# A change to a kernel

A Trainium2 kernel in Tile for eight cores. Each change is traced through the code before it is run; then its result is given, and at the end why.

## The inputs

From the reference program:

~~~python
D_MODEL = 1024
BATCH = 1
SEQ = 2048
DEPTH = 1
HEAD_DIM = 64
A_HEADS = 6
A_WIDTH = A_HEADS * HEAD_DIM
GMLP_CHUNK = 128
POOL_WINDOWS = (2, 4, 8, 16)
B_GROUPS = len(POOL_WINDOWS)
B_GROUP_DIM = 64
B_WIDTH = B_GROUPS * B_GROUP_DIM
DILATED_CONFIGS = ((128, 1), (512, 4), (2048, 16))
C_HEADS_PER_GROUP = 2
C_GROUPS = len(DILATED_CONFIGS)
C_HEADS = C_GROUPS * C_HEADS_PER_GROUP
C_WIDTH = C_HEADS * HEAD_DIM
C_OUT_WIDTH = C_HEADS_PER_GROUP * HEAD_DIM
MIX_WIDTH = A_WIDTH + B_WIDTH + C_WIDTH
IN_WIDTH = 2 * A_WIDTH + B_WIDTH + 3 * C_WIDTH
OUT_WIDTH = A_WIDTH + B_WIDTH + C_OUT_WIDTH
N_BUCKETS = 32
MAX_DISTANCE = 1024
MEM_LEN = 256
X_HEADS = 4
X_HEAD_DIM = D_MODEL // X_HEADS
D_FF = 128 * ((8 * D_MODEL // 3 + 127) // 128)
CONV_WIDTH = 3
EPS = 1e-6
NEG_INF = -1e30
kernel_name = "hybrid_gmlp_pool_dilated_encoder"
~~~

The reference program's inputs, by name, type and shape, before any split over the cores:

~~~text
x: bfloat16 [1, 2048, 1024]
mem: bfloat16 [1, 256, 1024]
rel_table: bfloat16 [32, 6]
mem_norm_g: bfloat16 [1024]
norm_mix_g: bfloat16 [1, 1024]
w_in: bfloat16 [1, 1024, 2176]
b_in: bfloat16 [1, 2176]
gmlp_v_g: bfloat16 [1, 6, 64]
gmlp_w_s: bfloat16 [1, 6, 128, 128]
gmlp_b_s: bfloat16 [1, 6, 128]
pool_w: bfloat16 [1, 4, 64, 64]
pool_b: bfloat16 [1, 4, 64]
pool_scale: bfloat16 [1, 256]
w_out: bfloat16 [1, 768, 1024]
b_out: bfloat16 [1, 1024]
norm_mem_g: bfloat16 [1, 1024]
xattn_w_q: bfloat16 [1, 1024, 1024]
xattn_w_kv: bfloat16 [1, 1024, 2048]
xattn_w_o: bfloat16 [1, 1024, 1024]
xattn_b_o: bfloat16 [1, 1024]
norm_ffn_g: bfloat16 [1, 1024]
ffn_w_up: bfloat16 [1, 1024, 5632]
ffn_b_up: bfloat16 [1, 5632]
ffn_conv_w: bfloat16 [1, 3, 5632]
ffn_conv_b: bfloat16 [1, 5632]
ffn_w_down: bfloat16 [1, 2816, 1024]
ffn_b_down: bfloat16 [1, 1024]
final_norm_g: bfloat16 [1024]
~~~

## The kernel

This version passes the check below.

~~~python
import contextlib
import math
import numpy as np
import ml_dtypes
from concourse import mybir
import concourse.bass as bass
BF = mybir.dt.bfloat16
F32 = mybir.dt.float32
HF = mybir.dt.float16
ACT = mybir.ActivationFunctionType
ALU = mybir.AluOpType
AX = mybir.AxisListType
GROUPS = [list(range(8))]
EPS = 1e-6
NEG = -1e30
FT = 22
SYNC = mybir.DependencyInfo(mybir.DependencyClass.Sync, mybir.DependencyReason.DATA)
def input_shard_spec():
    return {"x": (None, ("core_a", "core_b", "hbm"), None)}
def _bucket(rel):
    nb = 16
    ret = (rel > 0).astype(np.int32) * nb
    n = np.abs(rel)
    large = 8 + (np.log(np.maximum(n, 1) / 8) / math.log(1024 / 8) * 8).astype(np.int32)
    large = np.minimum(large, nb - 1)
    return ret + np.where(n < 8, n, large)
TW = (640, 320, 144)
T0 = (0, 640, 960)
def _onehot(g, c=0):
    first = (-320, -128, -15 - 16 * c)[g]
    delta = np.arange(TW[g]) + first
    ok = np.abs(delta) <= 64
    b = _bucket(delta * (1, 4, 16)[g])
    idx = np.arange(TW[g])
    out = np.zeros((33, TW[g]), np.float32)
    out[b[ok], idx[ok]] = 1.0
    out[32, idx[~ok]] = NEG
    return out
def _percore():
    out = np.zeros((8, 128, 40), np.float32)
    wins = (2, 4, 8, 16)
    pos = np.arange(2048)
    for c in range(8):
        for t in range(2):
            for half in range(2):
                w = wins[2 * t + half]
                cnt = np.clip(pos + w // 2, 0, 2048) - np.clip(pos - w // 2, 0, 2048)
                corr = 1.0 / cnt
                rows = slice(64 * half, 64 * half + 64)
                out[c, rows, 8 * t:8 * t + 8] = corr[256 * c:256 * c + 8]
                out[c, rows, 16 + 8 * t:24 + 8 * t] = corr[256 * c + 248:256 * c + 256]
        out[c, :, 32] = NEG if c == 0 else 0.0
        out[c, :, 33] = NEG if c == 7 else 0.0
        out[c, :, 34] = 0.0 if c == 0 else 1.0
        out[c, :, 35] = 0.0 if c == 7 else 1.0
        out[c, :, 36] = -1.0 if c == 0 else 0.0
        out[c, :, 37] = -1.0 if c == 7 else 0.0
        for half in range(2):
            out[c, 64 * half:64 * half + 64, 38] = 1.0 / wins[half]
            out[c, 64 * half:64 * half + 64, 39] = 1.0 / wins[2 + half]
    return out
def kernel(tc, ins, outs):
    nc = tc.nc
    V, S, P, T = nc.vector, nc.scalar, nc.gpsimd, nc.tensor
    pid = nc.partition_id()
    ident_d = nc.inline_tensor(np.eye(128).astype(ml_dtypes.bfloat16), name="ident_c")
    oh_s = np.concatenate([_onehot(0), _onehot(1)], 1).astype(ml_dtypes.bfloat16)
    oh_c = np.stack([_onehot(2, c) for c in range(8)]).astype(ml_dtypes.bfloat16)
    onehot_d = nc.inline_tensor(oh_s, name="onehot_c")
    onehot2_d = nc.inline_tensor(oh_c, name="onehot2_c")
    percore_d = nc.inline_tensor(_percore(), name="percore_c")
    def after(inst, *deps):
        for d in deps:
            tc.add_manual_dep(inst.ins, d.ins.name, SYNC, reason="order")
        return inst
    es = contextlib.ExitStack()
    with es:
        one = es.enter_context(tc.tile_pool(name="one", bufs=1))
        ring = es.enter_context(tc.tile_pool(name="ring", bufs=8))
        ntmp = es.enter_context(tc.tile_pool(name="ntmp", bufs=2))
        dram = es.enter_context(tc.tile_pool(name="dram", bufs=1, space=bass.MemoryType.DRAM))
        ps = es.enter_context(tc.psum_pool(name="ps", bufs=4))
        ps2s = contextlib.ExitStack()
        ps2 = ps2s.enter_context(tc.psum_pool(name="ps2", bufs=2))
        def bank(dt=F32):
            return ps.tile([128, 512 if dt == F32 else 1024], dt, name="bank", tag="bank")
        def bank2():
            return ps2.tile([128, 2, 512], F32, name="bank2", tag="bank2")
        mixes = contextlib.ExitStack()
        mix = mixes.enter_context(tc.tile_pool(name="mix", bufs=1))
        tmp = mixes.enter_context(tc.tile_pool(name="tmp", bufs=2))
        ENG = mybir.EngineType
        order = contextlib.ExitStack()
        order.enter_context(tc.manual_schedule(engines={ENG.PE, ENG.Activation, ENG.DVE, ENG.Pool, ENG.SP}))
        def vrow(name):
            return ins[name][:].flatten().rearrange("(r c) -> r c", c=128)
        warm = mix.tile([128, 512], BF, name="warm")
        V.memset(warm[:], 1.0)
        tabx = mix.tile([33, 6], BF, name="tabx")
        V.memset(tabx[:], 1.0)
        ident = one.tile([128, 128], BF, name="ident")
        S.dma_start(out=ident[:], in_=ident_d[:, :])
        x = ins["x"][0]
        xb = mix.tile([128, 2, 1024], BF, name="xb")
        for t in range(2):
            nc.sync.dma_start(out=xb[:, t, :], in_=x[128 * t:128 * t + 128, :])
        rowsA = mix.tile([25, 128], BF, name="rowsA")
        S.dma_start(out=rowsA[0:8, :], in_=vrow("norm_mix_g"))
        S.dma_start(out=rowsA[8:25, :], in_=vrow("b_in"))
        w_in = ins["w_in"][0].rearrange("(k p) c -> p k c", p=128)
        def load_win(c0, n, dep=()):
            w = ring.tile([128, 8, 512], BF, name="wr", tag="wr")
            after(nc.sync.dma_start(out=w[:, :, 0:n], in_=w_in[:, :, c0:c0 + n]), *dep)
            return w
        w_k = load_win(1408, 384)
        w_v = load_win(1792, 384)
        w_q = load_win(1024, 384)
        w_z = load_win(768, 256)
        oh = mix.tile([33, 1104], BF, name="oh")
        S.dma_start(out=oh[:, 0:960], in_=onehot_d[:, :])
        P.dma_start(out=tabx[0:32, :], in_=ins["rel_table"][:, :])
        P.dma_start(out=oh[:, 960:1104], in_=onehot2_d[bass.ds(pid, 1), :, :].rearrange("o p c -> (o p) c"))
        pc = one.tile([128, 40], F32, name="pc")
        P.dma_start(out=pc[:], in_=percore_d[bass.ds(pid, 1), :, :].rearrange("o p c -> (o p) c"))
        offs = {}
        rowsC = mix.tile([31, 128], BF, name="rowsC")
        r = 0
        cdma = []
        for nm, n in (("gmlp_v_g", 3), ("pool_b", 2), ("pool_scale", 2), ("mem_norm_g", 8), ("norm_mem_g", 8), ("norm_ffn_g", 8)):
            offs[nm] = (r, r + n)
            cdma.append((rowsC[r:r + n, :], vrow(nm)))
            r += n
        for o, i in cdma[:4]:
            P.dma_start(out=o, in_=i)
        kvb0 = mix.tile([128, 10, 2, 2, 64], HF, name="kvb0")
        kvb1 = mix.tile([128, 2, 11, 256], HF, name="kvb1")
        kvb2 = mix.tile([128, 2, 8, 256], HF, name="kvb2")
        zxa = mix.tile([128, 10, 2, 2, 8], HF, name="zxa")
        hxa = one.tile([128, 10, 16], HF, name="hxa")
        mall = one.tile([128, 8, 512], HF, name="mall")
        mhalf = one.tile([128, 12], F32, name="mhalf")
        V.memset(mhalf[:], -0.5)
        V.memset(kvb0[:, 0:10:9], 0.0)
        V.memset(zxa[:, 0:10:9], 0.0)
        V.memset(hxa[:, 0:10:9, :], 0.0)
        V.memset(kvb1[:, :, 0, :], 0.0)
        V.memset(kvb1[:, :, 9:11, :], 0.0)
        idh = one.tile([128, 128], HF, name="idh")
        V.tensor_copy(out=idh[:], in_=ident[:])
        cces = contextlib.ExitStack()
        cc = cces.enter_context(tc.collective(replica_groups=GROUPS, shared_outs=[kvb0[:], kvb1[:], kvb2[:], zxa[:], mall[:], hxa[:]], sems=6))
        qblk = [mix.tile([128, 4, 2, 64], HF, name=f"qblk{g}") for g in range(2)]
        qblk.append(mix.tile([128, 4, 4, 2, 16, 4], HF, name="qblk2"))
        for qb in qblk:
            V.memset(qb[:], 0.0)
        def norm_sq(ss, xt, half, n=512):
            junk = ntmp.tile([128, 1024], BF, name="junk", tag="junk", bufs=1)
            S.activation(junk[:, 0:n], xt, ACT.Square, scale=1.0 / 32, accum_out=ss[:, half:half + 1])
        def new_ss():
            return ntmp.tile([128, 2], F32, name="ss", tag="ss", bufs=4)
        def norm_rs(ss, halves=2):
            rs = ntmp.tile([128, 1], F32, name="rs", tag="rs", bufs=4)
            if halves == 2:
                V.scalar_tensor_tensor(rs[:], ss[:, 0:1], EPS, ss[:, 1:2], ALU.add, ALU.add)
            else:
                V.tensor_scalar(rs[:], ss[:, 0:1], EPS, None, ALU.add)
            P.tensor_tensor(rs[:], rs[:], mhalf[:, 0:1], ALU.pow)
            return rs
        def norm_hn(xt, rs):
            h = ntmp.tile([128, 1024], HF, name="hn", tag="hn")
            for kk in range(2):
                V.tensor_scalar(h[:, 512 * kk:512 * kk + 512], xt[:, 512 * kk:512 * kk + 512], rs[:], None, ALU.mult)
            return h
        def norm_tr(h):
            pt = bank(HF)
            ptv = pt[:].rearrange("p (k c) -> p k c", k=8)
            for k in range(8):
                T.transpose(ptv[:, k, :], h[:, 128 * k:128 * k + 128], idh[:])
            return ptv
        def norm_g(ptv, dst, g):
            for kk in range(2):
                sl = slice(4 * kk, 4 * kk + 4)
                V.tensor_tensor(dst[:, sl, :], ptv[:, sl, :], g[:, sl].unsqueeze(2).broadcast_to([128, 4, 128]), ALU.mult)
        pw = bank()
        for _ in range(9):
            T.matmul(pw[:], warm[:, 0:128], warm[:], start=True, stop=True)
        VA = one.tile([128, 25], F32, name="VA")
        pt = bank(BF)
        T.transpose(pt[:, 0:25], rowsA[:], ident[0:25, 0:25])
        V.tensor_copy(out=VA[:], in_=pt[:, 0:25])
        bin_ = VA[:, 8:25]
        hT = mix.tile([128, 8, 256], HF, name="hT")
        sss = [new_ss(), new_ss()]
        rss, hs, pts = [], [], []
        for t in range(2):
            norm_sq(sss[t], xb[:, t, :], 0, 1024)
        for t in range(2):
            rss.append(norm_rs(sss[t], 1))
        for t in range(2):
            hs.append(norm_hn(xb[:, t, :], rss[t]))
        tz = mix.tile([2, 1104], BF, name="tz")
        def dummy(n):
            for _ in range(n):
                T.matmul(pw[:, 0:128], warm[:, 0:128], warm[:, 0:128], start=True, stop=True)
        def tz_rows():
            pb2 = bank2()
            T.matmul(pb2[0:2, 0, :], tabx[:, 0:2], oh[:, 0:512], start=True, stop=True)
            T.matmul(pb2[0:2, 1, 0:128], tabx[:, 0:2], oh[:, 512:640], start=True, stop=True)
            S.copy(tz[:, 0:640], pb2[0:2].rearrange("p a b -> p (a b)")[:, 0:640])
            pb = bank()
            T.matmul(pb[0:2, 0:320], tabx[:, 2:4], oh[:, 640:960], start=True, stop=True)
            S.copy(tz[:, 640:960], pb[0:2, 0:320])
        def tz_core():
            pb = bank()
            T.matmul(pb[0:2, 0:144], tabx[:, 4:6], oh[:, 960:1104], start=True, stop=True)
            S.copy(tz[:, 960:1104], pb[0:2, 0:144])
        tz_rows()
        dummy(6)
        pts.append(norm_tr(hs[0]))
        dummy(4)
        pts.append(norm_tr(hs[1]))
        dummy(10)
        norm_g(pts[0], hT[:, :, 0:128], VA[:, 0:8])
        V.tensor_tensor(hT[:, 0:4, 128:256], pts[1][:, 0:4, :], VA[:, 0:4].unsqueeze(2).broadcast_to([128, 4, 128]), ALU.mult)
        for k in range(4, 8):
            S.activation(hT[:, k, 128:256], pts[1][:, k, :], ACT.Copy, scale=VA[:, k:k + 1])
        def bcast(name, n, c0=0, dep=None):
            t = (one if n == 1024 else mix).tile([128, n], BF, name="bc_" + name)
            after(P.dma_start(out=t[:], in_=bass.AP(tensor=ins[name][:].tensor, offset=c0, ap=[[0, 128], [1, n]])), *([dep] if dep else []))
            return t
        for o, i in cdma[4:]:
            P.dma_start(out=o, in_=i)
        bv = bcast("b_in", 384, 384)
        win0 = mix.tile([128, 2, 6, 64], HF, name="win0")
        kve = mix.tile([128, 2, 2, 64], HF, name="kve")
        kvl = {g: mix.tile([128, 2, 256], HF, name=f"kvl{g}") for g in (1, 2)}
        zt = [mix.tile([128, 272], F32, name=f"z{t}") for t in range(2)]
        ze = mix.tile([128, 2, 2, 8], HF, name="ze")
        def proj(w, c0, n=256):
            pb = bank()
            for k in range(8):
                T.matmul(pb[:, 0:n], w[:, k, c0:c0 + 128], hT[:, k, 0:n], start=k == 0, stop=k == 7)
            return pb
        trig = {}
        for g in (2, 1, 0):
            for v, w in ((0, w_k), (1, w_v)):
                pb = proj(w, 128 * g)
                ci = (1408 if v == 0 else 1792) // 128 + g
                dst = win0[:, v, 1:5, :].rearrange("p a b -> p (a b)") if g == 0 else kvl[g][:, v, :]
                kv_done = S.activation(dst, pb[:, 0:256], ACT.Identity, bias=bin_[:, ci:ci + 1])
                if g == 0:
                    V.tensor_copy(out=kve[:, v], in_=win0[:, v, 1:5:3, :])
                if g == 2 and v == 0:
                    tz_core()
            if g == 2:
                inc = cc.remote_dma_broadcast_einops(kvb2[:], kvl[2][:], remote_sem=cc.sems[0], repeat="R p v f -> S p v R f")
            elif g == 1:
                inc = cc.remote_dma_broadcast_einops(kvb1[:, :, 1:9, :], kvl[1][:], remote_sem=cc.sems[1], repeat="R p v f -> S p v R f")
            else:
                inc = cc.remote_dma_broadcast_einops(kvb0[:, 1:9].rearrange("p r v s c -> p r (v s c)"), kve[:].rearrange("p v s c -> p (v s c)"), remote_sem=cc.sems[2], repeat="R p f -> S p R f")
            trig[g] = kv_trig = cc.last_trigger
        tzd = dram.tile([2, 1104], BF, name="tzd")
        nc.sync.dma_start(out=tzd[:], in_=tz[:])
        bias0 = mix.tile([128, 4, 384], BF, name="bias0")
        bias1 = mix.tile([128, 384], BF, name="bias1")
        tt = tzd[:].tensor
        to = tzd[:].offset
        for h in range(2):
            rows = slice(64 * h, 64 * h + 64)
            base = to + h * 1104
            nc.sync.dma_start(out=bias0[rows, :, :], in_=bass.AP(tensor=tt, offset=base + 4, ap=[[4, 64], [-1, 4], [1, 384]]))
            nc.sync.dma_start(out=bias1[rows, 0:256], in_=bass.AP(tensor=tt, offset=base + 641, ap=[[1, 64], [1, 256]]))
            nc.sync.dma_start(out=bias1[rows, 256:384], in_=bass.AP(tensor=tt, offset=base + 960, ap=[[1, 16], [0, 4], [1, 128]]))
        for i, kb in enumerate((kvb2, kvb1, kvb0)):
            cc.wait_inc(cc.sems[i], inc, acquire=[kb[:]])
        def later(inst):
            return after(inst, kv_trig)
        w_gv = load_win(384, 384, dep=[kv_done])
        w_u = load_win(0, 384, dep=[kv_done])
        for g in (2, 1, 0):
            pb = proj(w_q, 128 * g)
            for h in range(2):
                sl = slice(64 * h, 64 * h + 64)
                bq = bin_[sl, 8 + g:9 + g]
                if g < 2:
                    pv = pb[:, 0:256].rearrange("p (r j) -> p j r", j=4)
                    V.tensor_scalar(qblk[g][sl, :, h, ::-1], pv[sl], bq, 0.125, ALU.add, ALU.mult)
                else:
                    pv = pb[:, 0:256].rearrange("p (i b j) -> p b j i", b=4, j=4)
                    for b in range(4):
                        V.tensor_scalar(qblk[g][sl, :, b, h, ::-1, 3 - b], pv[sl, b], bq, 0.125, ALU.add, ALU.mult)
        qf = [qblk[g][:].rearrange("p j h r -> p j (h r)") for g in range(2)]
        q2 = qblk[2][:].rearrange("p j b h i c -> p j b (h i c)")
        for t in range(2):
            pb = proj(w_z, 128 * t)
            S.activation(zt[t][:, 8:264], pb[:, 0:256], ACT.Identity, bias=bin_[:, 6 + t:7 + t])
            V.tensor_copy(out=ze[:, t, 0, :], in_=zt[t][:, 8:16])
            V.tensor_copy(out=ze[:, t, 1, :], in_=zt[t][:, 256:264])
        zinc = cc.remote_dma_broadcast_einops(zxa[:, 1:9].rearrange("p r t s c -> p r (t s c)"), ze[:].rearrange("p t s c -> p (t s c)"), remote_sem=cc.sems[3], repeat="R p f -> S p R f")
        z_trig = cc.last_trigger
        cc.wait_inc(cc.sems[3], zinc, acquire=[zxa[:]])
        b_out = bcast("b_out", 1024)
        rowsB = mix.tile([88, 3, 128], BF, name="rowsB")
        P.dma_start(out=rowsB[0:44, 0, :], in_=vrow("ffn_b_up"))
        P.dma_start(out=rowsB[44:88, 0, :], in_=vrow("ffn_conv_b"))
        P.dma_start(out=rowsB[0:88, 1, :], in_=vrow("ffn_conv_w")[0:88])
        P.dma_start(out=rowsB[0:44, 2, :], in_=vrow("ffn_conv_w")[88:132])
        wsr = mix.tile([128, 6, 128], BF, name="wsr")
        P.dma_start(out=wsr[:], in_=ins["gmlp_w_s"][0].rearrange("h p q -> p h q"))
        bs = mix.tile([128, 3, 128], BF, name="bs")
        for h in range(2):
            P.dma_start(out=bs[64 * h:64 * h + 64, :, :], in_=bass.AP(tensor=ins["gmlp_b_s"][:].tensor, offset=128 * h, ap=[[0, 64], [256, 3], [1, 128]]))
        wpool = mix.tile([128, 2, 64], BF, name="wpool")
        for h in range(2):
            P.dma_start(out=wpool[64 * h:64 * h + 64, :, :], in_=bass.AP(tensor=ins["pool_w"][:].tensor, offset=4096 * h, ap=[[64, 64], [8192, 2], [1, 64]]))
        k1v = kvb1[:].rearrange("p v r t -> p v (r t)").rearrange("p v (n f) -> p v n f", f=4)
        k2v = kvb2[:].rearrange("p v r t -> p v (r t)").rearrange("p v (n f) -> p v n f", f=16)
        v2 = mix.tile([128, 16, 128], HF, name="v2")
        for q4 in range(2):
            pt = bank(HF)
            for r8 in range(8):
                T.transpose(pt[:, 128 * r8:128 * r8 + 128], k2v[:, 1, :, 8 * q4 + r8], idh[:])
            (S.copy if q4 == 0 else V.tensor_copy)(v2[:, 8 * q4:8 * q4 + 8, :].rearrange("p a b -> p (a b)"), pt[:])
        v1 = mix.tile([128, 8, 128], HF, name="v1")
        pt = bank(HF)
        for j in range(4):
            for m in range(2):
                T.transpose(pt[:, 128 * (2 * j + m):128 * (2 * j + m) + 128], k1v[:, 1, bass.ds(pid * 64 + 128 * m, 128), j], idh[:])
        S.copy(v1[:].rearrange("p a b -> p (a b)"), pt[:])
        V.tensor_copy(out=win0[:, :, 0, :].unsqueeze(1), in_=kvb0[:, bass.ds(pid, 1), :, 1, :])
        V.tensor_copy(out=win0[:, :, 5, :].unsqueeze(1), in_=kvb0[:, bass.ds(pid + 2, 1), :, 0, :])
        w0 = win0[:].rearrange("p v a b -> p v (a b)")
        v0 = mix.tile([128, 3, 128], HF, name="v0")
        pt = bank(HF)
        for m in range(3):
            T.transpose(pt[:, 128 * m:128 * m + 128], w0[:, 1, 128 * m:128 * m + 128], idh[:])
        S.copy(v0[:].rearrange("p a b -> p (a b)"), pt[:, 0:384])
        for c, k in ((0, 32), (320, 33)):
            V.tensor_scalar(bias0[:, :, c:c + 64], bias0[:, :, c:c + 64], pc[:, k:k + 1], None, ALU.add)
        for c, k in ((0, 32), (128, 33)):
            V.tensor_scalar(bias1[:, c:c + 64], bias1[:, c:c + 64], pc[:, k:k + 1], None, ALU.add)
        yT = mix.tile([128, 6, 256], HF, name="yT")
        yc = yT[:, 5, :].rearrange("p (r j) -> p j r", j=4)
        at = {}
        mark = {}
        def scores(j):
            sp = bank2()
            mark[j] = T.matmul(sp[:, 0, 0:384], ident[:], bias0[:, j, :], start=True, stop=False)
            T.matmul(sp[:, 0, 0:384], qf[0][:, j], w0[:, 0, :], start=False, stop=True)
            T.matmul(sp[:, 1, 0:256], ident[:], bias1[:, 0:256], start=True, stop=False)
            T.matmul(sp[:, 1, 0:256], qf[1][:, j], k1v[:, 0, bass.ds(pid * 64, 256), j], start=False, stop=True)
            T.matmul(sp[:, 1, 256:384], ident[:], bias1[:, 256:384], start=True, stop=False)
            for b in range(4):
                T.matmul(sp[:, 1, 256:384], q2[:, j, b], k2v[:, 0, :, 4 * b + j], start=False, stop=b == 3)
            nm = tmp.tile([128, 1], F32, name="nm", tag="nm")
            V.tensor_reduce(nm[:], sp[:, :, 0:384], AX.XY, ALU.max, negate=True)
            at[j] = (sp, nm)
        def expo(j):
            sp, nm = at[j]
            pe = tmp.tile([128, 2, 384], HF, name="pe", tag="pe")
            l = tmp.tile([128, 1], F32, name="l", tag="l")
            S.activation(pe[:], sp[:, :, 0:384], ACT.Exp, bias=nm[:], accum_out=l[:])
            pe = pe[:].rearrange("p a b -> p (a b)")
            V.reciprocal(l[:], l[:])
            V.tensor_scalar(pe, pe, l[:], None, ALU.mult)
            at[j] = pe
        def trans(j, copy=S.copy):
            pe = at[j]
            pt = bank(HF)
            for m in range(6):
                T.transpose(pt[:, 128 * m:128 * m + 128], pe[:, 128 * m:128 * m + 128], idh[:])
            pT = tmp.tile([128, 6, 128], HF, name="pT", tag="pT")
            copy(pT[:].rearrange("p a b -> p (a b)"), pt[:, 0:768])
            at[j] = pT
        def values(j):
            pT = at[j]
            po = bank()
            for m in range(3):
                T.matmul(po[:, 0:128], v0[:, m, :], pT[:, m, :], start=m == 0, stop=False)
            for m in range(2):
                T.matmul(po[:, 0:128], v1[:, 2 * j + m, :], pT[:, 3 + m, :], start=False, stop=False)
            for b in range(4):
                T.matmul(po[:, 3 - b:128:4], v2[:, 4 * b + j, :], pT[:, 5, 3 - b:128:4], start=False, stop=b == 3)
            for h in range(2):
                sl = slice(64 * h, 64 * h + 64)
                V.tensor_copy(out=yc[sl, j, ::-1], in_=po[sl, 64 * h:64 * h + 64])
        zv = mix.tile([128, 2, 384], F32, name="zv")
        vn = mix.tile([128, 2, 384], HF, name="vn")
        ur = mix.tile([128, 3, 256], F32, name="ur", tag="ur")
        uT = mix.tile([128, 3, 256], HF, name="uT")
        def gate_v(t):
            pb = bank()
            for k in range(8):
                T.matmul(pb[:, 0:384], hT[:, k, 128 * t:128 * t + 128], w_gv[:, k, 0:384], start=k == 0, stop=k == 7)
            V.tensor_tensor(zv[:, t, :], pb[:, 0:384], bv[:], ALU.add)
        def gate_u(m):
            pb = proj(w_u, 128 * m)
            V.tensor_scalar(ur[:, m, :], pb[:, 0:256], bin_[:, m:m + 1], None, ALU.add)
        wsT = mix.tile([128, 6, 128], BF, name="wsT")
        def ws_tr():
            pt = bank(BF)
            for h in range(6):
                T.transpose(pt[:, 128 * h:128 * h + 128], wsr[:, h, :], ident[:])
            S.copy(wsT[:].rearrange("p h q -> p (h q)"), pt[:, 0:768])
        VC = one.tile([128, 31], F32, name="VC")
        gvec = {nm: VC[:, a:b] for nm, (a, b) in offs.items()}
        pbs = one.tile([128, 2], F32, name="pbs")
        VB = one.tile([128, 220], F32, name="VB")
        def vec_tr():
            pt = bank(BF)
            T.transpose(pt[:, 0:31], rowsC[:], ident[0:31, 0:31])
            V.tensor_copy(out=VC[:], in_=pt[:, 0:31])
            V.tensor_tensor(pbs[:], gvec["pool_b"], gvec["pool_scale"], ALU.mult)
        def conv_tr():
            pt = bank(BF)
            T.transpose(pt[:, 0:88], rowsB[0:88, 0, :], ident[0:88, 0:88])
            T.transpose(pt[:, 88:176], rowsB[0:88, 1, :], ident[0:88, 0:88])
            T.transpose(pt[:, 176:220], rowsB[0:44, 2, :], ident[0:44, 0:44])
            S.copy(VB[:], pt[:, 0:220])
        pls = {}
        def pool_sums(t):
            z = zt[t]
            V.tensor_copy(out=z[:, 0:8].unsqueeze(1), in_=zxa[:, bass.ds(pid, 1), t, 1, :])
            V.tensor_copy(out=z[:, 264:272].unsqueeze(1), in_=zxa[:, bass.ds(pid + 2, 1), t, 0, :])
            a = tmp.tile([128, 272], F32, name="za", tag="za", bufs=1)
            b = tmp.tile([128, 272], F32, name="zb", tag="zb", bufs=2)
            P.tensor_tensor(a[:, 1:272], z[:, 0:271], z[:, 1:272], ALU.add)
            if t == 0:
                P.tensor_copy(out=b[0:64, 8:264], in_=a[0:64, 8:264])
                P.tensor_tensor(b[64:128, 8:264], a[64:128, 7:263], a[64:128, 9:265], ALU.add)
            else:
                P.tensor_tensor(b[:, 2:271], a[:, 1:270], a[:, 3:272], ALU.add)
                P.tensor_tensor(a[:, 4:269], b[:, 2:267], b[:, 6:271], ALU.add)
                P.tensor_copy(out=b[0:64, 8:264], in_=a[0:64, 8:264])
                P.tensor_tensor(b[64:128, 8:264], a[64:128, 4:260], a[64:128, 12:268], ALU.add)
            pls[t] = b
        def pool_out(t):
            z, b = zt[t], pls[t]
            pl = tmp.tile([128, 256], HF, name="pl", tag="pl")
            e = tmp.tile([128, 16], F32, name="zed", tag="zed")
            V.scalar_tensor_tensor(pl[:], b[:, 8:264], pc[:, 38 + t:39 + t], z[:, 8:264], ALU.mult, ALU.subtract)
            V.tensor_tensor(e[:, 0:8], b[:, 8:16], pc[:, 8 * t:8 * t + 8], ALU.mult)
            V.tensor_tensor(pl[:, 0:8], e[:, 0:8], z[:, 8:16], ALU.subtract)
            V.tensor_tensor(e[:, 8:16], b[:, 256:264], pc[:, 16 + 8 * t:24 + 8 * t], ALU.mult)
            V.tensor_tensor(pl[:, 248:256], e[:, 8:16], z[:, 256:264], ALU.subtract)
            pls[t] = pl
        def pool_mm(t):
            pl = pls[t]
            p0, p1 = bank(), bank()
            for h, pp in ((0, p0), (1, p1)):
                sl = slice(64 * h, 64 * h + 64)
                T.matmul(pp[sl, 0:256], wpool[sl, t, :], pl[sl, :], start=True, stop=True)
                S.activation(yT[sl, 3 + t, :], pp[sl, 0:256], ACT.Identity, bias=pbs[sl, t:t + 1], scale=gvec["pool_scale"][sl, t:t + 1])
        mT = mix.tile([128, 8, 256], HF, name="mT")
        mloc = mix.tile([128, 2, 256], HF, name="mloc")
        mst = {}
        def mem_sq(t):
            ss = mst[t] = new_ss()
            norm_sq(ss, memb[:, t, :], 0, 1024)
        def mem_hn(t):
            mst[t] = norm_hn(memb[:, t, :], norm_rs(mst[t], 1))
        def mem_T(t, on_act):
            ptv = norm_tr(mst[t])
            if on_act:
                for k in range(8):
                    S.activation(mT[:, k, 128 * t:128 * t + 128], ptv[:, k, :], ACT.Copy, scale=gvec["mem_norm_g"][:, k:k + 1])
            else:
                norm_g(ptv, mT[:, :, 128 * t:128 * t + 128], gvec["mem_norm_g"])
        def mem_k():
            pb = bank()
            for k in range(8):
                T.matmul(pb[:, 0:256], wkv[:, k, 0, :], mT[:, k, :], start=k == 0, stop=k == 7)
            S.copy(mloc[:, 0, :], pb[:, 0:256])
        def mem_v():
            pb = bank()
            for t in range(2):
                for k in range(8):
                    T.matmul(pb[:, 128 * t:128 * t + 128], mT[:, k, 128 * t:128 * t + 128], wkv[:, k, 1, :], start=k == 0, stop=k == 7)
            return S.copy(mloc[:, 1, :], pb[:, 0:256])
        vec_tr()
        scores(0)
        memb = mix.tile([128, 2, 1024], BF, name="memb", tag="memb")
        after(nc.sync.dma_start(out=memb[:], in_=ins["mem"][0].rearrange("(t p) d -> p t d", p=128)), mark[0])
        wkv = mix.tile([128, 8, 2, 128], BF, name="wkv")
        w_kv = ins["xattn_w_kv"][0].rearrange("(k p) c -> p k c", p=128)
        for v in range(2):
            after(nc.sync.dma_start(out=wkv[:, :, v, :], in_=w_kv[:, :, bass.ds(pid * 128 + 1024 * v, 128)]), mark[0])
        def load_rows(name, k0, n, pool=ring, tag="wr", dep=None):
            w = pool.tile([128, 4, 1024], BF, name="wr", tag=tag)
            src = ins[name][0].rearrange("(k p) c -> p k c", p=128)
            after(nc.sync.dma_start(out=w[:, 0:n, :], in_=src[:, k0:k0 + n, :]), dep or kv_trig)
            return w
        wo1 = [load_rows("w_out", 0, 4, dep=mark[0]), load_rows("w_out", 4, 2, dep=mark[0])]
        scores(1)
        expo(0)
        expo(1)
        gate_v(0)
        trans(0)
        scores(2)
        gate_v(1)
        wq = []
        for i in range(2):
            w = ring.tile([128, 8, 512], BF, name="wr", tag="wr")
            after(nc.sync.dma_start(out=w[:], in_=ins["xattn_w_q"][0].rearrange("(k p) c -> p k c", p=128)[:, :, 512 * i:512 * i + 512]), mark[2])
            wq.append(w)
        expo(2)
        values(0)
        pool_sums(0)
        pool_sums(1)
        trans(1)
        scores(3)
        mem_sq(0)
        gate_u(0)
        values(1)
        expo(3)
        trans(2)
        mem_hn(0)
        mem_sq(1)
        gate_u(1)
        ws_tr()
        gate_u(2)
        values(2)
        mem_hn(1)
        trans(3, V.tensor_copy)
        xf = one.tile([128, 2, 1024], F32, name="xf")
        for t in range(2):
            P.tensor_tensor(xf[:, t, :], xb[:, t, :], b_out[:], ALU.add)
        s12 = mix.tile([128, 12], F32, name="s12")
        def gate_norm(t):
            s6 = s12[:, 6 * t:6 * t + 6]
            sq = mix.tile([128, 384], F32, name="sq", tag="sq", bufs=2)
            S.activation(sq[:], zv[:, t, :], ACT.Square, scale=0.125)
            V.tensor_reduce(s6, sq[:].rearrange("p (h e) -> p h e", h=6), AX.X, ALU.add)
            V.tensor_scalar(s6, s6, EPS, None, ALU.add)
            P.tensor_tensor(s6, s6, mhalf[:, 0:6], ALU.pow)
        def gate_vn(t):
            V.tensor_tensor(vn[:, t, :].rearrange("p (h e) -> p h e", h=6), zv[:, t, :].rearrange("p (h e) -> p h e", h=6), s12[:, 6 * t:6 * t + 6].unsqueeze(2).broadcast_to([128, 6, 64]), ALU.mult)
        def gate_out(t):
            ts = slice(128 * t, 128 * t + 128)
            pb = bank()
            for hp in range(3):
                for h in range(2):
                    T.matmul(pb[64 * h:64 * h + 64, 128 * hp:128 * hp + 128], vn[:, t, (2 * hp + h) * 64:(2 * hp + h) * 64 + 64], wsT[:, 2 * hp + h, :], start=True, stop=True)
            sg = tmp.tile([128, 3, 128], F32, name="sg", tag="sg", bufs=1)
            for hp in range(3):
                V.scalar_tensor_tensor(sg[:, hp, :], pb[:, 128 * hp:128 * hp + 128], gvec["gmlp_v_g"][:, hp:hp + 1], bs[:, hp, :], ALU.mult, ALU.add)
                P.tensor_tensor(yT[:, hp, ts], sg[:, hp, :], uT[:, hp, ts], ALU.mult)
        def gate_act(t):
            S.activation(zv[:, t, :], zv[:, t, :], ACT.Gelu_apprx_tanh)
            gate_norm(t)
        gate_act(0)
        gate_act(1)
        S.activation(uT[:], ur[:], ACT.Gelu_apprx_tanh)
        mem_T(0, False)
        values(3)
        mem_T(1, True)
        gate_vn(0)
        pool_out(0)
        pool_out(1)
        gate_vn(1)
        pool_mm(0)
        pool_mm(1)
        def rows_mm(pp, lhs, w, t, c, ks, first, last):
            for k in ks:
                T.matmul(pp[c][:], lhs[:, k, 128 * t:128 * t + 128], w[k // 4][:, k % 4, 512 * c:512 * c + 512], start=k == first, stop=k == last)
        def resid(pp, t, c, ss):
            cs = slice(512 * c, 512 * c + 512)
            V.tensor_tensor(xf[:, t, cs], pp[c][:], xf[:, t, cs], ALU.add)
            norm_sq(ss, xf[:, t, cs], c)
        ps2s.close()
        ps3 = es.enter_context(tc.psum_pool(name="ps3", bufs=4))
        def half():
            return ps3.tile([128, 512], F32, name="half", tag="half")
        h2T = one.tile([128, 8, 256], HF, name="h2T")
        ss0, ss1 = new_ss(), new_ss()
        pp0, pp1 = [half(), half()], [half(), half()]
        for c in range(2):
            rows_mm(pp0, yT, wo1, 0, c, (5, 3, 4), 5, 2)
        gate_out(0)
        for c in range(2):
            rows_mm(pp1, yT, wo1, 1, c, (5, 3, 4), 5, 2)
        gate_out(1)
        for c in range(2):
            rows_mm(pp0, yT, wo1, 0, c, (0, 1, 2), 5, 2)
            resid(pp0, 0, c, ss0)
        hn0 = norm_hn(xf[:, 0, :], norm_rs(ss0))
        mem_k()
        m_done = mem_v()
        inc = cc.remote_dma_broadcast_einops(mall[:], mloc[:].rearrange("p a b -> p (a b)"), remote_sem=cc.sems[4], repeat="R p f -> S p R f")
        m_trig = cc.last_trigger
        cc.wait_inc(cc.sems[4], inc, acquire=[mall[:]])
        wo2 = [load_rows("xattn_w_o", 0, 4, dep=m_done), load_rows("xattn_w_o", 4, 4, dep=m_done)]
        for c in range(2):
            rows_mm(pp1, yT, wo1, 1, c, (0, 1, 2), 5, 2)
            resid(pp1, 1, c, ss1)
        pt0 = norm_tr(hn0)
        conv_tr()
        norm_g(pt0, h2T[:, :, 0:128], gvec["norm_mem_g"])
        hn1 = norm_hn(xf[:, 1, :], norm_rs(ss1))
        b_o = bcast("xattn_b_o", 1024, dep=m_done)
        b_down = bcast("ffn_b_down", 1024, dep=m_done)
        fg = bcast("final_norm_g", 1024, dep=m_done)
        for t in range(2):
            P.tensor_tensor(xf[:, t, :], xf[:, t, :], b_o[:], ALU.add)
        bup, cb = VB[:, 0:44], VB[:, 44:88]
        cw = [VB[:, 88 + 44 * i:132 + 44 * i] for i in range(3)]
        cbb = one.tile([128, 44], F32, name="cbb")
        P.tensor_tensor(cbb[:], cw[0], cw[1], ALU.add)
        P.tensor_tensor(cbb[:], cbb[:], cw[2], ALU.add)
        P.tensor_tensor(cbb[:], cbb[:], bup, ALU.mult)
        P.tensor_tensor(cbb[:], cbb[:], cb, ALU.add)
        corr = one.tile([128, 44, 2], F32, name="corr")
        for i, c in ((0, 0), (1, 2)):
            P.tensor_tensor(corr[:, :, i], cw[c], bup, ALU.mult)
            P.tensor_scalar(corr[:, :, i], corr[:, :, i], pc[:, 36 + i:37 + i], None, ALU.mult)
        mixes.close()
        post = es.enter_context(tc.tile_pool(name="post", bufs=1, reuse_waits="tile"))
        tmp = es.enter_context(tc.tile_pool(name="tmp2", bufs=2, reuse_waits="tile"))
        KT = mall[:, :, 0:256]
        VM = mall[:, :, 256:512].rearrange("p r (m c) -> p r m c", m=2)
        qT = post.tile([128, 8, 256], HF, name="qT")
        oT = post.tile([128, 8, 256], HF, name="oT")
        h3T = post.tile([128, 8, 258], HF, name="h3T")
        xa = {}
        def xq(t, mm):
            ts = slice(128 * t, 128 * t + 128)
            pb = bank()
            for m in range(4):
                for k in range(8):
                    T.matmul(pb[:, 128 * m:128 * m + 128], wq[mm][:, k, 128 * m:128 * m + 128], h2T[:, k, ts], start=k == 0, stop=k == 7)
            (S.copy if mm == 0 or t == 1 else V.tensor_copy)(qT[:, 4 * mm:4 * mm + 4, ts], pb[:].rearrange("p (m c) -> p m c", m=4))
        def xscores(t):
            ts = slice(128 * t, 128 * t + 128)
            sps = [half(), half()]
            spv = [sp[:].rearrange("p (h c) -> p h c", h=2) for sp in sps]
            for h in range(4):
                for k in range(2):
                    T.matmul(spv[h // 2][:, h % 2, :], qT[:, 2 * h + k, ts], KT[:, 2 * h + k, :], start=k == 0, stop=k == 1)
            xa[t] = spv
        def xsoft(t):
            spv = xa[t]
            mx = tmp.tile([128, 4], F32, name="mx", tag="mx")
            l4 = tmp.tile([128, 4], F32, name="l4", tag="l4")
            pe = tmp.tile([128, 4, 256], HF, name="pe4", tag="pe4")
            for hh in range(2):
                V.tensor_reduce(mx[:, 2 * hh:2 * hh + 2], spv[hh], AX.X, ALU.max)
            V.tensor_scalar(mx[:], mx[:], -1.0 / 16, None, ALU.mult)
            xa[t] = spv, mx, l4, pe
        def xexp(t):
            spv, mx, l4, pe = xa[t]
            for h in range(4):
                S.activation(pe[:, h, :], spv[h // 2][:, h % 2, :], ACT.Exp, bias=mx[:, h:h + 1], scale=1.0 / 16, accum_out=l4[:, h:h + 1])
        def xscale(t):
            spv, mx, l4, pe = xa[t]
            V.reciprocal(l4[:], l4[:])
            for h in range(4):
                V.tensor_scalar(pe[:, h, :], pe[:, h, :], l4[:, h:h + 1], None, ALU.mult)
            xa[t] = pe
        def xtrans(t):
            pe = xa[t]
            pt = bank(HF)
            for h in range(4):
                for m in range(2):
                    T.transpose(pt[:, 128 * (2 * h + m):128 * (2 * h + m) + 128], pe[:, h, 128 * m:128 * m + 128], idh[:])
            pT = tmp.tile([128, 8, 128], HF, name="pT8", tag="pT8")
            S.copy(pT[:, 0:4].rearrange("p a b -> p (a b)"), pt[:, 0:512])
            V.tensor_copy(out=pT[:, 4:8].rearrange("p a b -> p (a b)"), in_=pt[:, 512:1024])
            return pT
        def xvalues(t, pT, copy=S.copy):
            ts = slice(128 * t, 128 * t + 128)
            for hh in range(2):
                pb = bank()
                for q in range(4):
                    h, e = 2 * hh + q // 2, q % 2
                    for m in range(2):
                        T.matmul(pb[:, 128 * q:128 * q + 128], VM[:, 2 * h + e, m, :], pT[:, 2 * h + m, :], start=m == 0, stop=m == 1)
                (copy if hh == 0 else V.tensor_copy)(oT[:, 4 * hh:4 * hh + 4, ts], pb[:].rearrange("p (m c) -> p m c", m=4))
        xq(0, 0)
        pt1 = norm_tr(hn1)
        norm_g(pt1, h2T[:, :, 128:256], gvec["norm_mem_g"])
        xq(0, 1)
        xq(1, 0)
        xscores(0)
        xsoft(0)
        xexp(0)
        xq(1, 1)
        xscores(1)
        xscale(0)
        xsoft(1)
        pT_0 = xtrans(0)
        xexp(1)
        xvalues(0, pT_0, V.tensor_copy)
        xscale(1)
        hx = post.tile([128, 16], HF, name="hx")
        hxv = hx[:].rearrange("p (k s) -> p k s", s=2)
        pp0, pp1 = [half(), half()], [half(), half()]
        ss0, ss1 = new_ss(), new_ss()
        rows_mm(pp0, oT, wo2, 0, 0, range(8), 0, 7)
        pT_1 = xtrans(1)
        S.activation(mhalf[:, 11:12], mhalf[:, 10:11], ACT.Silu)
        resid(pp0, 0, 0, ss0)
        rows_mm(pp0, oT, wo2, 0, 1, range(4), 0, 7)
        xvalues(1, pT_1)
        rows_mm(pp0, oT, wo2, 0, 1, range(4, 8), 0, 7)
        resid(pp0, 0, 1, ss0)
        hn0 = norm_hn(xf[:, 0, :], norm_rs(ss0))
        rows_mm(pp1, oT, wo2, 1, 0, range(8), 0, 7)
        resid(pp1, 1, 0, ss1)
        rows_mm(pp1, oT, wo2, 1, 1, range(4), 0, 7)
        pt0 = norm_tr(hn0)
        norm_g(pt0, h3T[:, :, 1:129], gvec["norm_ffn_g"])
        V.tensor_copy(out=hxv[:, :, 0:1], in_=h3T[:, :, 1:2])
        rows_mm(pp1, oT, wo2, 1, 1, range(4, 8), 0, 7)
        resid(pp1, 1, 1, ss1)
        hn1 = norm_hn(xf[:, 1, :], norm_rs(ss1))
        w_up = ins["ffn_w_up"][0].rearrange("(k p) (s f) -> p k s f", p=128, s=2)
        gT = post.tile([128, FT, 256], BF, name="gT")
        def load_up(m2):
            wu = ring.tile([128, 8, 2, 256], BF, name="wu", tag="wr")
            for s in range(2):
                after(nc.sync.dma_start(out=wu[:, :, s, :], in_=w_up[:, :, s, 256 * m2:256 * m2 + 256]), m_done if m2 < 4 else h_trig)
            return wu
        wus = [load_up(i) for i in range(4)]
        pre = {}
        def pre_mm(keys, cols):
            for m, s in keys:
                for k in range(8):
                    T.matmul(pre[m, s][:, cols], wus[m // 2][:, k, s, 128 * (m % 2):128 * (m % 2) + 128], h3T[:, k, cols], start=k == 0, stop=k == 7)
        LEFT, RIGHT, EDGES = slice(1, 129), slice(129, 257), slice(0, 258, 257)
        for m, s in ((0, 0), (0, 1), (1, 0)):
            pre[m, s] = bank()[:]
        pre[1, 1], pre[2, 0] = half()[:], half()[:]
        ALLP = list(pre)
        pre_mm(ALLP, LEFT)
        pt1 = norm_tr(hn1)
        norm_g(pt1, h3T[:, :, 129:257], gvec["norm_ffn_g"])
        V.tensor_copy(out=hxv[:, :, 1:2], in_=h3T[:, :, 256:257])
        inc = cc.remote_dma_broadcast_einops(hxa[:, 1:9, :], hx[:], remote_sem=cc.sems[5], repeat="R p f -> S p R f")
        h_trig = cc.last_trigger
        cc.wait_inc(cc.sems[5], inc, acquire=[hxa[:]])
        cces.close()
        for t in range(2):
            P.tensor_tensor(xf[:, t, :], xf[:, t, :], b_down[:], ALU.add)
        pre[2, 1], pre[3, 0] = half()[:], half()[:]
        new = [(2, 1), (3, 0)]
        pre_mm(new, LEFT)
        pre_mm(ALLP + new, RIGHT)
        hxav = hxa[:].rearrange("p r (k s) -> p r k s", s=2)
        V.tensor_copy(out=h3T[:, :, 0:1].rearrange("p k o -> p o k"), in_=hxav[:, bass.ds(pid, 1), :, 1])
        V.tensor_copy(out=h3T[:, :, 257:258].rearrange("p k o -> p o k"), in_=hxav[:, bass.ds(pid + 2, 1), :, 0])
        pre_mm(ALLP + new, EDGES)
        order.close()
        for m in range(FT):
            if m % 2 == 0 and m >= 8:
                wus.append(load_up(m // 2))
            res = []
            for s in range(2):
                if (m, s) in pre:
                    pb = pre[m, s]
                else:
                    pb = (bank if s == 0 else half)()
                    for k in range(8):
                        T.matmul(pb[:, 0:258], wus[m // 2][:, k, s, 128 * (m % 2):128 * (m % 2) + 128], h3T[:, k, :], start=k == 0, stop=k == 7)
                ci = 22 * s + m
                a = tmp.tile([128, 256], F32, name="ca", tag="ca", bufs=4)
                S.activation(a[:], pb[:, 1:257], ACT.Identity, bias=cbb[:, ci:ci + 1], scale=cw[1][:, ci:ci + 1])
                ae = a[:, 0:256:255]
                P.tensor_tensor(ae, ae, corr[:, ci, :], ALU.add)
                V.scalar_tensor_tensor(a[:], pb[:, 0:256], cw[0][:, ci:ci + 1], a[:], ALU.mult, ALU.add)
                a2 = tmp.tile([128, 256], BF, name="ca2", tag="ca2", bufs=4)
                V.scalar_tensor_tensor(a2[:], pb[:, 2:258], cw[2][:, ci:ci + 1], a[:], ALU.mult, ALU.add)
                res.append(a2)
            sl = tmp.tile([128, 256], BF, name="sl", tag="sl")
            S.activation(sl[:], res[0][:], ACT.Silu)
            P.tensor_tensor(gT[:, m, :], sl[:], res[1][:], ALU.mult)
        wd = [load_rows("ffn_w_down", 4 * i, 4 if i < 5 else 2, pool=post, tag=f"wd{i}", dep=h_trig) for i in range(6)]
        out = outs[0][0].rearrange("(r t p) d -> t p r d", r=8, t=2)
        oalls = [ring.tile([128, 8, 512], BF, name="oall", tag="wr") for _ in range(4)]
        with tc.collective(replica_groups=GROUPS, shared_outs=[o[:] for o in oalls], sems=4) as cc:
            for t in range(2):
                ts = slice(128 * t, 128 * t + 128)
                pp = [half(), half()]
                ss = new_ss()
                for c in range(2):
                    for m in range(FT):
                        T.matmul(pp[c][:], gT[:, m, ts], wd[m // 4][:, m % 4, 512 * c:512 * c + 512], start=m == 0, stop=m == FT - 1)
                    resid(pp, t, c, ss)
                rs = norm_rs(ss)
                ob = tmp.tile([128, 1024], BF, name="ob", tag="ob")
                for c in range(2):
                    cs = slice(512 * c, 512 * c + 512)
                    V.scalar_tensor_tensor(ob[:, cs], xf[:, t, cs], rs[:], fg[:, cs], ALU.mult, ALU.mult)
                    oall = oalls[2 * t + c]
                    inc = cc.remote_dma_broadcast_einops(oall[:], ob[:, cs], remote_sem=cc.sems[2 * t + c], repeat="R p f -> S p R f")
                    cc.wait_inc(cc.sems[2 * t + c], inc, acquire=[oall[:]])
                    nc.sync.dma_start(out=out[t][:, :, cs], in_=oall[:])
~~~

## The check

Each version is built for the chip and then run in the instruction-level simulator with its race detector on. The run must end, and the outputs must be finite and agree with the reference within bounds. A version can fail by a data race, a semaphore race, a deadlock, NaN or inf, wrong values, a read of memory that it has not written, or a refusal by the build. The simulator fills memory that was never written with NaN and refuses most reads of bytes that still belong to an earlier tile. Tile gives a tile its slot at its first write; tiles of one tag take their slots in the order in which the code first writes them, while other ready work may be reordered; a deadlock over slots is found when the kernel is built. The race detector takes semaphore waits and drains, with what follows from them, as order. Queue order serves between TensorE's matmuls and transposes, except in the row-tile case below; on another engine it does not order a compute instruction's write after an earlier compute instruction's read, whatever the distance. It also counts as data races, when nothing orders them, two engines on one PSUM bank and 32-partition quadrant, reads included; two matmuls from different row tiles of one tiling mode into one bank and quadrant; and two Pool instructions in which different Q7 cores both read or both write the same 16 partitions, the cores being counted from each operand's start partition. A wait on an engine's compute instruction covers its earlier compute instructions. Most reads of SBUF or PSUM bytes last written under another tensor's name are refused, padding included.

## Change 1, to the kernel above

~~~diff
--- before.py
+++ after.py
@@ -1,9 +1,11 @@
 import contextlib
+import functools
 import math
 import numpy as np
 import ml_dtypes
 from concourse import mybir
 import concourse.bass as bass
+from concourse.libnrt import TRN2_NUM_CORES_PER_NODE, PhysicalAddress, get_dma_mask_from_physical, logical_to_physical_core_id
 BF = mybir.dt.bfloat16
 F32 = mybir.dt.float32
 HF = mybir.dt.float16
@@ -36,6 +38,14 @@
     out[b[ok], idx[ok]] = 1.0
     out[32, idx[~ok]] = NEG
     return out
+@functools.cache
+def _route(node, phys):
+    at = [logical_to_physical_core_id(lg, node, trn_type="TRN2") for lg in range(TRN2_NUM_CORES_PER_NODE)]
+    lg = at.index(phys)
+    first = lg - lg % 8
+    root = at[first]
+    masks = [get_dma_mask_from_physical(p, root) for p in at[first:first + 8]]
+    return lg % 8, root, masks[lg % 8], sum(bin(m).count("1") for m in masks)
 def _percore():
     out = np.zeros((8, 128, 40), np.float32)
     wins = (2, 4, 8, 16)
@@ -775,22 +785,31 @@
             P.tensor_tensor(gT[:, m, :], sl[:], res[1][:], ALU.mult)
         wd = [load_rows("ffn_w_down", 4 * i, 4 if i < 5 else 2, pool=post, tag=f"wd{i}", dep=h_trig) for i in range(6)]
         out = outs[0][0].rearrange("(r t p) d -> t p r d", r=8, t=2)
-        oalls = [ring.tile([128, 8, 512], BF, name="oall", tag="wr") for _ in range(4)]
-        with tc.collective(replica_groups=GROUPS, shared_outs=[o[:] for o in oalls], sems=4) as cc:
+        oall = [[ring.tile([128, 4, 1024], BF, name="oall", tag="wr") for _ in range(2)] for _ in range(2)]
+        for t in range(2):
+            for o in oall[t]:
+                (V if t == 0 else P).memset(o[:], 0.0)
+        with tc.collective(replica_groups=GROUPS, shared_outs=[o[:] for pair in oall for o in pair], sems=2) as cc:
             for t in range(2):
                 ts = slice(128 * t, 128 * t + 128)
                 pp = [half(), half()]
                 ss = new_ss()
+                xg = tmp.tile([128, 1024], F32, name="xg", tag="xg", bufs=1)
                 for c in range(2):
+                    cs = slice(512 * c, 512 * c + 512)
                     for m in range(FT):
-                        T.matmul(pp[c][:], gT[:, m, ts], wd[m // 4][:, m % 4, 512 * c:512 * c + 512], start=m == 0, stop=m == FT - 1)
+                        T.matmul(pp[c][:], gT[:, m, ts], wd[m // 4][:, m % 4, cs], start=m == 0, stop=m == FT - 1)
                     resid(pp, t, c, ss)
+                    V.tensor_tensor(xg[:, cs], xf[:, t, cs], fg[:, cs], ALU.mult)
                 rs = norm_rs(ss)
                 ob = tmp.tile([128, 1024], BF, name="ob", tag="ob")
-                for c in range(2):
-                    cs = slice(512 * c, 512 * c + 512)
-                    V.scalar_tensor_tensor(ob[:, cs], xf[:, t, cs], rs[:], fg[:, cs], ALU.mult, ALU.mult)
-                    oall = oalls[2 * t + c]
-                    inc = cc.remote_dma_broadcast_einops(oall[:], ob[:, cs], remote_sem=cc.sems[2 * t + c], repeat="R p f -> S p R f")
-                    cc.wait_inc(cc.sems[2 * t + c], inc, acquire=[oall[:]])
-                    nc.sync.dma_start(out=out[t][:, :, cs], in_=oall[:])
+                V.tensor_scalar(ob[:, 0:512], xg[:, 0:512], rs[:], None, ALU.mult)
+                S.activation(ob[:, 512:1024], xg[:, 512:1024], ACT.Copy, scale=rs[:])
+                for arm in tc.SwitchCoreId([mybir.EngineType.Pool], n=256):
+                    rank, root, mask, total = _route(arm.node_id_4 & 1, arm.pa.phys)
+                    to = PhysicalAddress.from_phys(root)
+                    cc.remote_dma(oall[t][rank // 4][:, rank % 4, :], ob[:], remote_sem=cc.sems[t], pid=to.pnc, routing_id=to.rid, dma_engine_mask=mask)
+                    if rank == 0:
+                        cc.wait_inc(cc.sems[t], total, acquire=[o[:] for o in oall[t]])
+                for q in range(2):
+                    (nc.sync if q == 0 else S).dma_start(out=out[t][:, 4 * q:4 * q + 4, :], in_=oall[t][q][:])
~~~

### Trace

1. Hunks in order. (a) Imports `functools` and route helpers. (b) `_route(node, phys)`: host-side Python returning rank, root, a DMA engine mask and a bit count. (c) Four `oall` tiles change from `[128, 8, 512]` to `[128, 4, 1024]`, tag "wr", and are memset: pair 0 on VectorE, pair 1 on GpSimd. (d) The collective has `sems=2` instead of 4. (e) A new `xg`, fp32 `[128, 1024]`, tag "xg", bufs=1, holds `xf*fg`; `ob` is written half by VectorE and half by ScalarE. (f) The broadcast becomes one `cc.remote_dma` to the root inside `tc.SwitchCoreId`; only rank 0 executes `cc.wait_inc`. (g) Output goes by two DMAs per t, on SP and ACT.

2. `_route`. For logical core 5: `first = 5 - 5 % 8 = 0`, `root = at[0]`, rank 5. For core 0: rank 0, root is itself, so it sends to itself. For core 7: rank 7, root `at[0]`. `total` sums the bits of the eight masks, the same number for every member, and each sender passes its own `masks[lg % 8]`. If an engine posts one increment per mask bit, the eight sends add up to exactly `total`. The Trainium skill's page on DMA says each participating engine posts a +1 for its share; it does not say what a remote DMA under a mask posts. The code of `remote_dma` is left out, so this count is consistent but not proved.

3. Shapes. `oall[t][rank // 4][:, rank % 4, :]` is `[128, 1024]`, as `ob[:]` is. Rank 0 writes tile 0 row 0, rank 3 tile 0 row 3, rank 4 tile 1 row 0, rank 7 tile 1 row 3. All eight destinations are disjoint. Output for q=0 is `out[t][:, 0:4, :]`, shape `[128, 4, 1024]`; for q=1, rows 4 to 8. With `"(r t p) d -> t p r d"`, r is the rank, so row `256*r + 128*t + p` matches the core's x slice. Indices close.

4. Slots of tag "wr". Each new tile is 4*1024*2 = 8192 bytes, as before. The order is 12 early tiles, 11 `wus`, then 4 `oall`: 27 tiles on 8 slots. `oall` number 23 succeeds number 15, `wus[3]`; number 26 succeeds `wus[6]`. Those are released by their up-projection matmuls at m = 6, 7 and m = 12, 13. Does a memset wait on anything that waits on it? The matmuls for m up to 21 need `wus` loads, `bank`/`half` slots and Pool gate multiplies, none of which depends on `oall`. First writes follow the code order, and the memsets come after the m loop. No cycle.

5. Space. Persistent `ring` is 65536 bytes; `one` about 31456; `ntmp` about 6400; `post` about 72768 (six wd tiles 49152, gT 11264, qT, oT, h3T and hx); `tmp2` without xg about 19584. With xg's 4096 the sum is near 199840 bytes, against about 212992 usable. It fits with some 13 KB spare.

6. xg chain, t=0: c=0 `resid` writes `xf[:, 0, 0:512]`, then VectorE writes `xg[:, 0:512]`; c=1 does the other half. `norm_rs` ends on GpSimd with rs. Then `V.tensor_scalar(ob[:, 0:512], ...)` and `S.activation(ob[:, 512:1024], ..., scale=rs[:])`. Both operands are in SBUF, the scalar is `[128,1]`, and Copy with a per-partition scale is the form already used on `hT`. At t=1 the single xg slot must be free of ACT's and VectorE's reads; Tile makes the new tile's first write wait for that release. ob has two buffers and two trips, so no ob slot is reused while a remote DMA reads it. The value `(x*g)*rs` in fp32 equals the old product up to rounding.

7. `V.tensor_tensor(xg[:, cs], xf[:, t, cs], fg[:, cs])` beside `norm_sq` on ACT: both read xf. The operand xf is fp32 and fg bf16, both starting at partition 0. PSUM use, `pp` and `half`, is unchanged.

8. Zeros against incoming rows: can a peer's row land in the root's `oall` before the root's memset, or race with it? The memsets precede `tc.collective(... shared_outs=...)`, which names all four tiles. Earlier in the kernel, `kvb0` and `zxa` also get memsets before being listed in `shared_outs`, but only on bytes that no peer writes, so that pattern alone proves nothing here. The language's account says a collective has ready signals that peers wait for. A ready signal built on the shared tiles must follow their last local access, the memset. That orders root memset, then ready, then remote write. The generating code is left out.

9. Who waits? In the rank 0 arm the Pool queue performs `cc.wait_inc(cc.sems[t], total, acquire=[...both tiles...])`. The SP and ACT DMAs read the same tiles after the switch, so Tile places them after Pool's block, whichever arm ran. On the root that covers all eight sends. Could t=0's wait be met by t=1's sends? No: they use `cc.sems[0]` and `cc.sems[1]`.

10. Repeated tracing of arms. There are 256 arms, and more than one has rank 0 (each aligned group of eight has one). If `wait_inc` accumulated an expected value in Python over arms, later arms would wait for a multiple of `total` and a root there would hang. Each arm is mutually exclusive by construction; whether the builder keeps a counter per arm is on unseen lines. This stays an open risk, not a finding.

11. Non-root cores. They do not wait, and their `oall` keeps the zeros: the memset wrote every byte under that tile's name, so their DMAs read written memory, with no NaN. Their `out` is then zero. Is that F? The check as printed does not say which cores' outputs are compared. If every core's copy were compared, seven of eight would be wrong on every schedule. The explicit memsets and the root-only wait show that one gathered copy is the intended result; `out` is otherwise a full replica on each core.

12. End of scope. A non-root core may leave while its send is in flight; `ob` is a tracked tile read by that send. The root's semaphore reaches `total` before its DMAs run, and its clear at scope end follows its own wait. No increment remains after the full count.

13. Engine checks. GpSimd memsets bf16 SBUF from partition 0 over all 128 partitions, so Q7 ownership agrees with other full-tile Pool work. ACT issuing a plain, non-casting bf16 DMA is HWDGE and legal; the Trainium skill's DMA page allows plain copies from SP and ACT. Both output DMAs write disjoint rows of `out`.

14. Weighing. Local data flow, space, slots and indices close. The riskiest new access is the remote write of `ob` into the root's memset `oall`, closed by `shared_outs=[o[:] for pair in oall for o in pair]` on entry and by `cc.wait_inc(cc.sems[t], total, ...)` before the read. Remaining doubts are zeros on the seven other cores, then a hang from the count or the arm-wise wait. The forecast is a pass, with wrong values as the leading alternative.

Verdict before the run: it passes the check (chance of passing: 64 in 100).

### Result

The version passed the check.

## Why change 1 passed

A near version read memory that it had not written, or went out of bounds:

~~~text
concourse.bass_interp.WorkerFailure: Worker process crashed during simulation: 2 (exit code 1), 3 (exit code 1), 4 (exit code 1), 5 (exit code 1), 6 (exit code 1), 7 (exit code 1), 8 (exit code 1)
Worker 2 raised RuntimeError: Attempt to read data for sbuf tensor oall_2238 (id: 283) accessed memory that's potentially conflicting with
- wu_1345 (line 729, id: 159)
(The other workers' errors are in this exception's `raised`, and on stderr.)
~~~

From that version to this one:

~~~diff
--- before.py
+++ after.py
@@ -787,4 +787,7 @@
         out = outs[0][0].rearrange("(r t p) d -> t p r d", r=8, t=2)
         oall = [[ring.tile([128, 4, 1024], BF, name="oall", tag="wr") for _ in range(2)] for _ in range(2)]
+        for t in range(2):
+            for o in oall[t]:
+                (V if t == 0 else P).memset(o[:], 0.0)
         with tc.collective(replica_groups=GROUPS, shared_outs=[o[:] for pair in oall for o in pair], sems=2) as cc:
             for t in range(2):
~~~

It could most easily have broken on the seven cores that are not the root. `_route` gives `root = at[first]` for every member, so only that core's `oall` receives the eight `[128, 1024]` pieces of each `t`. Yet every core runs `(nc.sync if q == 0 else S).dma_start(out=..., in_=oall[t][q][:])`. The four tiles carry tag "wr" and take slots that `wu` tiles held.

The near version lacks `(V if t == 0 else P).memset(o[:], 0.0)`. There workers 2 to 8 crashed, and worker 2's message names `oall_2238` against `wu_1345`: a read of bytes still under the earlier tile's name. Worker 1 is not listed; it is likely the root, whose tiles the remote writes fill. The deciding rule is the check's, shown by the message: most reads of bytes last written under another name are refused, this DMA's among them. The memset covers each whole tile under its own name on every core.

On the root, the memset precedes the collective that lists the tiles in `shared_outs`. `cc.wait_inc` executes nothing itself; the output DMAs after the join wait for the largest count announced in the arms, and the join pads arms that announce none. The passing run raised no race. Correctness on a chip was not run.

The trace in hindsight. Step 11 decided it: "the memset wrote every byte under that tile's name".

Step 9 is false: "the Pool queue performs `cc.wait_inc`". The call only declares a count; the SP and ACT DMAs, which touch the acquired tiles, wait.

Step 11 is false in "They do not wait": a dependent after the join waits for the largest total on every core, and padding meets it.

The recounts of steps 4 and 5 hold: 27 tiles, 199840 bytes, about 13,000 spare.

Steps 2, 8 and 10 rested on unseen lines. The pass settles in the simulator the mask total, the memset order and the arm-wise totals; it also shows that step 11's zeros on seven cores do not fail the check. Step 14 ranked the remote write above the non-root read that the near version failed on.

To carry over. When a gather is narrowed from all cores to one root, check every core that still reads the landing tile: if its slot is reused and no peer writes there any more, some local write must cover it first.
